# A change to a kernel

A Trainium2 kernel in Tile for eight cores. Each change is traced through the code before it is run; then its result is given, and at the end why.

## The inputs

From the reference program:

~~~python
D_MODEL = 1024
BATCH = 1
SEQ = 512
DEPTH = 2
GRID_W = 64
NA_HEADS = 8
NA_HEAD_DIM = 64
NA_WIN_ROWS = 8
NA_WIN_COLS = 16
NA_WIDTH = NA_HEADS * NA_HEAD_DIM
MLA_HEADS = 8
MLA_Q_RANK = 384
MLA_KV_RANK = 256
MLA_NOPE_DIM = 64
MLA_ROPE_DIM = 32
MLA_V_DIM = 64
MLA_WIDTH = MLA_HEADS * MLA_V_DIM
ROPE_BASE = 10000.0
Q_BLOCK = 128
N_EXPERTS = 16
EC_CAPACITY = 2
EXPERT_FF = 1024
PLE_DIM = 256
RMS_EPS = 1e-6
IN_SPLITS = [NA_WIDTH, NA_WIDTH, NA_WIDTH, MLA_Q_RANK, MLA_KV_RANK, MLA_ROPE_DIM, D_MODEL, D_MODEL]
IN_COLS = sum(IN_SPLITS)
IN_CUTS = [int(c) for c in np.cumsum(IN_SPLITS)[:-1]]
kernel_name = "hybrid_na_mla_ec_moe_encoder"
_drawn_inputs = setup_float32
def setup_float32(seed: int = 0) -> dict:
    key = jax.random.key(0)
    ks = jax.random.split(key, 24)
    def nrm(k, shape, scale):
        return jax.random.normal(k, shape, jnp.float32) * scale
    def gain(k, shape):
        return 1.0 + 0.01 * jax.random.normal(k, shape, jnp.float32)
    L, D = DEPTH, D_MODEL
    return {
        "x": nrm(ks[0], (BATCH, SEQ, D), 1.0),
        "p": nrm(ks[1], (DEPTH, BATCH, SEQ, PLE_DIM), 1.0),
        "norm_mix": gain(ks[2], (L, D)),
        "w_in": nrm(ks[3], (L, D, IN_COLS), D ** -0.5),
        "na_rpb": nrm(ks[4], (L, NA_HEADS, 2 * NA_WIN_ROWS - 1, 2 * NA_WIN_COLS - 1), 0.02),
        "mla_q_norm": gain(ks[5], (L, MLA_Q_RANK)),
        "mla_wq_up": nrm(ks[6], (L, MLA_Q_RANK, MLA_HEADS * (MLA_NOPE_DIM + MLA_ROPE_DIM)), MLA_Q_RANK ** -0.5),
        "mla_kv_norm": gain(ks[7], (L, MLA_KV_RANK)),
        "mla_wkv_up": nrm(ks[8], (L, MLA_KV_RANK, MLA_HEADS * (MLA_NOPE_DIM + MLA_V_DIM)), MLA_KV_RANK ** -0.5),
        "w_na_o": nrm(ks[9], (L, NA_WIDTH, D), NA_WIDTH ** -0.5),
        "w_mla_o": nrm(ks[10], (L, MLA_WIDTH, D), MLA_WIDTH ** -0.5),
        "w_out": nrm(ks[11], (L, D, D), D ** -0.5),
        "norm_moe": gain(ks[12], (L, D)),
        "w_router": nrm(ks[13], (L, D, N_EXPERTS), D ** -0.5),
        "moe_w1": nrm(ks[14], (L, N_EXPERTS, D, EXPERT_FF), D ** -0.5),
        "moe_w3": nrm(ks[15], (L, N_EXPERTS, D, EXPERT_FF), D ** -0.5),
        "moe_w2": nrm(ks[16], (L, N_EXPERTS, EXPERT_FF, D), EXPERT_FF ** -0.5),
        "norm_ple": gain(ks[17], (L, D)),
        "ple_gate_w": nrm(ks[18], (L, D, D), D ** -0.5),
        "ple_w": nrm(ks[19], (L, PLE_DIM, D), PLE_DIM ** -0.5),
        "norm_final": gain(ks[20], (D,)),
    }
def setup_float32(seed=0):
    import zlib
    import numpy as np
    out = dict(_drawn_inputs(seed))
    spreads = {}
    factors = {'norm_mix': 8.0,
     'na_rpb': 8.0,
     'mla_q_norm': 8.0,
     'mla_kv_norm': 8.0,
     'norm_moe': 4.176,
     'norm_ple': 185.445,
     'norm_final': 200.0}
    for name, (base, spread) in spreads.items():
        noise = np.random.default_rng([zlib.crc32(name.encode()), seed]).standard_normal(out[name].shape)
        drawn = base * np.exp(spread * noise) if base else spread * noise
        out[name] = __import__('jax').numpy.asarray(drawn.astype(out[name].dtype))
    for name, factor in factors.items():
        out[name] = (out[name] * factor).astype(out[name].dtype)
    return out
def setup_inputs():
    return {k: jnp.asarray(v).astype(jnp.bfloat16) for k, v in setup_float32(0).items()}
~~~

## The kernel

This version passes the check below. Parts that the changes do not touch are left out, as marked.

~~~python
import numpy as np
import ml_dtypes
import concourse.bass as bass
from concourse import mybir
BF = mybir.dt.bfloat16
F16 = mybir.dt.float16
F32 = mybir.dt.float32
A = mybir.AluOpType
AF = mybir.ActivationFunctionType
AX = mybir.AxisListType
CORES = ("core_a", "core_b", "hbm")
GROUP = [list(range(8))]
NEG = -30000.0
EPS = 1e-6
NT2 = 18
NW = 8
PIECES = ((0, 4), (4, 2), (6, 2))
PARTS = [slice(a, a + n) for a, n in PIECES]
E = mybir.EngineType
def input_shard_spec():
    return {
        "x": (None, CORES, None),
        "p": (None, None, CORES, None),
        "na_rpb": (None, CORES, None, None),
        "moe_w1": (None, CORES, None, None),
        "moe_w3": (None, CORES, None, None),
        "moe_w2": (None, CORES, None, None),
    }
def _win_start(c):
    return int(np.clip(c - 8, 0, 48))
BLK_START = [0, 8, 24, 32]
KIND_OF_BLK = [0, 1, 1, 2]
KIND_DELTA = [0, -8, -16]
def _tables():
# ... lines 35 to 72 left out
    t["rope"] = np.tile(rope, (1, 4, 1, 1))
    return t
def kernel(tc, ins, outs):
# ... lines 76 to 79 left out
    rpb_pad = nc.dram_tensor("rpb_pad", [2, 15, 64], BF, kind="Internal")
    out = outs[0]
    with tc.sbuf_pool(name="const", bufs=1) as cp, tc.sbuf_pool(name="wts", bufs=1) as wp, \
            tc.sbuf_pool(name="work", bufs=1) as sp, tc.psum_pool(name="ps", bufs=8) as pp, \
            tc.manual_schedule(engines={E.PE, E.Activation, E.DVE, E.Pool, E.SP}):
        def psum():
            return pp.tile([128, 512], F32, name="bank", tag="bank", bufs=6)
        def psum1():
            return pp.tile([128, 512], F32, name="gbank", tag="gbank", bufs=2)
        def t2(name, shape=(128, 8, 64), dt=F32):
            return sp.tile(list(shape), dt, name=name, tag="t2", bufs=NT2)
        ident = cp.tile([128, 128], F32, name="ident")
        identb = cp.tile([128, 128], BF, name="identb")
        identh = cp.tile([128, 128], F16, name="identh")
        misc = cp.tile([128, 128], F32, name="misc")
        thr = cp.tile([128, 15, 64], BF, name="thr")
        rope = cp.tile([128, 2, 64], F32, name="rope")
        ones = cp.tile([128, 128], F32, name="ones")
        bones = cp.tile([128, 128], F32, name="bones")
        id2 = cp.tile([128, 64], BF, name="id2")
# ... lines 100 to 103 left out
        g32 = cp.tile([128, 66], F32, name="g32")
        eps2 = cp.tile([64, 2], F32, name="eps2")
        mhalf = cp.tile([64, 2], F32, name="mhalf")
        wrout = cp.tile([128, 2, 8, 16], BF, name="wrout")
        rpbs = cp.tile([15, 2, 64], BF, name="rpbs")
        bias_t = [cp.tile([128, 3, 256], BF, name=f"bias{i}") for i in range(2)]
        gatew = cp.tile([1, 8], F32, name="gatew")
        nc.sync.dma_start(out=x_tok[:], in_=ins["x"][0, :, :])
        nc.scalar.dma_start(out=identb[:], in_=dram["identb"][:, :])
        nc.sync.dma_start(out=grow0[0:16, :], in_=ins["norm_mix"].rearrange("l (k p) -> (l k) p", p=128))
        nc.scalar.dma_start(out=grow0[16:22, :], in_=ins["mla_q_norm"].rearrange("l (k p) -> (l k) p", p=128))
        nc.scalar.dma_start(out=grow0[22:26, :], in_=ins["mla_kv_norm"].rearrange("l (k p) -> (l k) p", p=128))
        nc.sync.dma_start(out=ident[:], in_=dram["ident"][:, :])
        nc.vector.memset(ones[:], 1.0)
        nc.scalar.activation(gatew[0:1, 4:8], ones[0:1, 0:4], AF.Exp)
        gate_ins = [None]
        def gated(d):
            if gate_ins[0] is not None:
                tc.add_manual_dep(d.ins, gate_ins[0], mybir.DependencyInfo(mybir.DependencyClass.Sync, mybir.DependencyReason.DATA), reason="pace")
        def wchunk(name, src, tag="w", bufs=NW, shape=(128, 8, 512)):
            t = wp.tile(list(shape), BF, name=name, tag=tag, bufs=bufs)
            gated(nc.sync.dma_start(out=t[:], in_=src))
            return t
        W = [{}, {}]
        def kp(ap):
            return ap.rearrange("(k p) c -> p k c", p=128)
        def load_lat(l):
            w = W[l]
            win = kp(ins["w_in"][l])
            w["lat"] = wp.tile([128, 8, 704], BF, name=f"wlat{l}", tag="wlat", bufs=1)
            gated(nc.sync.dma_start(out=w["lat"][:, :, 0:672], in_=win[:, :, 1536:2208]))
        def load_up(l):
            w = W[l]
            up = wp.tile([128, 4352], BF, name=f"wup{l}", tag="wup", bufs=1)
            w["qup"] = up[:, 0:2304].rearrange("p (k c) -> p k c", k=3)
            w["kvup"] = up[:, 2304:4352].rearrange("p (k c) -> p k c", k=2)
            gated(nc.sync.dma_start(out=w["qup"], in_=kp(ins["mla_wq_up"][l])))
        def load_kvup(l):
            gated(nc.sync.dma_start(out=W[l]["kvup"], in_=kp(ins["mla_wkv_up"][l])))
        def load_nq(l):
            win = kp(ins["w_in"][l])
            W[l]["h"] = wp.tile([128, 8, 512], BF, name=f"wh{l}", tag="wh", bufs=1)
            for i, o in enumerate((0, 1024, 512)):
                gated(nc.sync.dma_start(out=W[l]["h"][:, :, 64 * i:64 * i + 64], in_=win[:, :, bass.ds(pid * 64 + o, 64)]))
        def load_g(l):
            win = kp(ins["w_in"][l])
            for i in range(2):
                gated(nc.sync.dma_start(out=W[l]["h"][:, :, 192 + 128 * i:320 + 128 * i], in_=win[:, :, bass.ds(pid * 128 + 2208 + 1024 * i, 128)]))
        def load_o(l):
            W[l]["oa"] = wchunk(f"woa{l}", kp(ins["w_na_o"][l]), shape=(128, 4, 1024))
            W[l]["ob"] = wchunk(f"wob{l}", kp(ins["w_mla_o"][l]), shape=(128, 4, 1024))
        def load_out(l, i):
            W[l].setdefault("out", []).append(wchunk(f"wout{l}_{i}", kp(ins["w_out"][l])[:, :, 512 * i:512 * i + 512]))
        def load_moe(l, e, names):
            d = W[l].setdefault(f"moe{e}", {})
            for n in names:
                src = kp(ins["moe_" + n][l, e])
                d[n] = [wchunk(f"{n}_{l}_{e}_{i}", src[:, :, 512 * i:512 * i + 512]) for i in range(2)]
        def load_w3(l, e, i):
            src = kp(ins["moe_w3"][l, e])
            W[l][f"moe{e}"].setdefault("w3", []).append(wchunk(f"w3_{l}_{e}_{i}", src[:, :, 512 * i:512 * i + 512]))
        def load_w2(l):
            W[l]["pw"] = []
            for k in range(2):
                t = t2(f"pw{l}_{k}", (128, 1024), BF)
                gated(nc.sync.dma_start(out=t[:], in_=ins["ple_w"][l, 128 * k:128 * k + 128, :]))
                W[l]["pw"].append(t)
            for e, i in ((0, 0), (1, 0), (0, 1), (1, 1)):
                src = kp(ins["moe_w2"][l, e])
                tag, bufs = {(0, 0): ("wlat", 1), (1, 0): ("wup", 1), (0, 1): ("wh", 1)}.get((e, i), ("w", NW))
                W[l][f"moe{e}"].setdefault("w2", []).append(wchunk(f"w2_{l}_{e}_{i}", src[:, :, 512 * i:512 * i + 512], tag=tag, bufs=bufs))
        def load_ple(l, i):
            W[l].setdefault("pg", []).append(wchunk(f"pg{l}_{i}", kp(ins["ple_gate_w"][l])[:, :, 512 * i:512 * i + 512]))
        nc.vector.memset(rpbs[:], 0.0)
        load_lat(0)
        load_nq(0)
        load_up(0)
        nc.sync.dma_start(out=rope[:], in_=dram["rope"][bass.ds(pid, 1), :, :, :].rearrange("o d t c -> (o d) t c"))
        nc.sync.dma_start(out=rpbs[:, :, 16:47], in_=ins["na_rpb"][:, 0, :, :].rearrange("l a b -> a l b"))
        nc.sync.dma_start(out=rpb_pad[:, :, :].rearrange("l a b -> a l b"), in_=rpbs[:])
        gts = []
        mask = t2("mask", (128, 3, 256), BF)
        onehot_t = sp.tile([120, 2, 8, 128], BF, name="onehot", tag="e4", bufs=3)
        onehot = [onehot_t[:, i] for i in range(2)]
        def load_consts():
            for ch in range(2):
                gated(nc.sync.dma_start(out=onehot[ch], in_=dram["onehot"][:, 1024 * ch:1024 * ch + 1024].rearrange("p (b c) -> p b c", b=8)))
            for l in range(2):
                gt = sp.tile([120, 2, 48], BF, name="gt", tag="gt", bufs=2)
                for ch in range(2):
                    src = bass.AP(rpb_pad[:, :, :].tensor, l * 960 + ch * 8, [[64, 15], [1, 8], [1, 48]])
                    gated(nc.sync.dma_start(out=gt[:, ch, :], in_=src))
                gts.append(gt)
                if l == 0:
                    gated(nc.sync.dma_start(out=mask[:], in_=dram["mask"][:, :].rearrange("p (a b) -> p a b", a=3)))
        def load_misc():
            for l in range(2):
                gated(nc.sync.dma_start(out=p_tok[:, l, :], in_=ins["p"][l, 0, :, :]))
            gated(nc.sync.dma_start(out=misc[:], in_=dram["misc"][:, :]))
            for l in range(2):
                gated(nc.sync.dma_start(out=wrout[:, l], in_=ins["w_router"][l].rearrange("(k p) e -> p k e", p=128)))
            gated(nc.sync.dma_start(out=grow[0:16, :], in_=ins["norm_moe"].rearrange("l (k p) -> (l k) p", p=128)))
            gated(nc.sync.dma_start(out=grow[16:32, :], in_=ins["norm_ple"].rearrange("l (k p) -> (l k) p", p=128)))
            gated(nc.sync.dma_start(out=grow[32:40, :], in_=ins["norm_final"].rearrange("(k p) -> k p", p=128)))
        nc.vector.memset(mhalf[:], -0.5)
        nc.vector.memset(eps2[:, 0:1], 384.0 * EPS)
# ... lines 210 to 217 left out
        warmsrc = cp.tile([128, 512], BF, name="warmsrc")
        nc.gpsimd.memset(warmsrc[:], 0.0)
        def warm(n):
            ps = psum()
            for _ in range(n):
                nc.tensor.matmul(ps[:], warmsrc[:, 0:128], warmsrc[:], start=True, stop=True)
        def split(src, shape, name, lo=True, scale=None):
            hi = sp.tile(shape, F16, name=name + "_hi", tag=name + "_hi")
            if scale is None:
                nc.scalar.copy(hi[:], src)
            else:
                nc.scalar.mul(hi[:], src, scale)
            if not lo:
                return [hi]
            lw = sp.tile(shape, F16, name=name + "_lo", tag=name + "_lo")
            if scale is None:
                nc.vector.tensor_sub(lw[:], src, hi[:])
            else:
                nc.vector.scalar_tensor_tensor(out=lw[:], in0=src, scalar=scale, in1=hi[:], op0=A.mult, op1=A.subtract)
            return [hi, lw]
        def col_rstd(reds, eps, name, between=None, after=None, fill=(2, 2)):
            n = len(reds)
            ps = psum()
            for i, r in enumerate(reds):
                for j, rk_ in enumerate(r):
                    nc.tensor.matmul(ps[0:64, i:i + 1], rk_, ones[:, 0:1], start=(j == 0), stop=(j == len(r) - 1))
                    if n == 1 and j == 3:
                        warm(1)
            sm = sp.tile([64, n], F32, name="sm" + name, tag=f"sm{n}", bufs=2)
            if n == 1:
                nc.vector.tensor_scalar(out=sm[:], in0=ps[0:64, 0:1], scalar1=eps, scalar2=None, op0=A.add)
            else:
                nc.vector.tensor_tensor(out=sm[:], in0=ps[0:64, 0:n], in1=eps, op=A.add)
            rsd = sp.tile([64, n], F32, name="rsd" + name, tag=f"rsd{n}", bufs=2)
            nc.gpsimd.tensor_tensor(out=rsd[:], in0=sm[:], in1=mhalf[:, 0:n], op=A.pow)
            if between is not None:
                between()
            elif after is not None:
                after((0,))
                warm(1)
            else:
                warm(fill[0])
            for i in range(n):
                nc.tensor.matmul(ps[:, 64 + 64 * i:128 + 64 * i], rsd[:, i:i + 1].to_broadcast([64, 128]), ident[0:64, 0:64], start=True, stop=True)
            if after is not None:
                after((1,))
            elif between is None:
                warm(fill[1])
            return ps[:, 64:64 + 64 * n]
        HV = (slice(0, 4), slice(4, 8))
        def rms_apply(xt, gain, lo=True, f32=False, after=None, parts=None, fill=(2, 3)):
            sq, xg, h = t2("sq"), t2("xg"), t2("h")
            for v in parts or HV:
                nc.scalar.activation(sq[:, v], xt[:, v], AF.Square)
            nc.gpsimd.tensor_tensor(out=xg[:], in0=xt[:], in1=gain.unsqueeze(2).to_broadcast([128, 8, 64]), op=A.mult)
            rs = col_rstd([[sq[:, k, :] for k in range(8)]], 1024.0 * EPS, "n", after=after, fill=fill)
            for v in HV:
                nc.vector.tensor_tensor(out=h[:, v], in0=xg[:, v], in1=rs.unsqueeze(1).to_broadcast([128, 4, 64]), op=A.mult)
            if f32:
                return h
            hi = sp.tile([128, 8, 64], F16, name="h_hi", tag="h_hi")
            for v in HV:
                nc.scalar.copy(hi[:, v], h[:, v])
            if not lo:
                return [hi]
            lw = sp.tile([128, 8, 64], F16, name="h_lo", tag="h_lo")
            for v in HV:
                nc.vector.tensor_sub(lw[:, v], h[:, v], hi[:, v])
            return [hi, lw]
        def accum(ps, pairs):
            n = len(pairs)
            for i, (lt, rt) in enumerate(pairs):
                nc.tensor.matmul(ps, lt, rt, start=(i == 0), stop=(i == n - 1))
        def mark():
            gate_ins[0] = nc.gpsimd.memset(gatew[0:1, 0:1], 0.0).ins.name
        def coll(outs):
            cm = tc.collective(replica_groups=GROUP, shared_outs=outs, sems=len(outs))
            return cm, cm.__enter__()
        def close(cm):
            cm.__exit__(None, None, None)
        warm(5)
        xt = sp.tile([128, 8, 64], F32, name="xt0", tag="xt", bufs=2)
        psx = pp.tile([128, 8, 64], BF, name="psx", tag="bank", bufs=6)
        for k in range(8):
            nc.tensor.transpose(psx[:, k, :], x_tok[:, k * 128:(k + 1) * 128], identb[0:64, 0:64])
        warm(4)
        nc.vector.tensor_copy(xt[:], psx[:])
        psg = pp.tile([128, 26], BF, name="psg", tag="bank", bufs=6)
        nc.tensor.transpose(psg[:], grow0[:], identb[0:26, 0:26])
        for a, b, sc in ((0, 16, 32.0), (16, 22, float(np.sqrt(384.0))), (22, 26, 16.0)):
            nc.vector.tensor_scalar(out=g32[:, a:b], in0=psg[:, a:b], scalar1=sc, scalar2=None, op0=A.mult)
        def gain(i, l):
            o = (0, 26, 42, 58)[i] + 8 * l
            return g32[:, o:o + 8]
        def prep_kr(l):
            lat = W[l]["lat"]
            krv = lat[:, :, 640:704].rearrange("p k (r g s d) -> p k r g s d", r=2, g=2, s=2)
            for s in range(2):
                nc.gpsimd.tensor_copy(krv[:, :, 1, :, s, :], krv[:, :, 0, :, 1 - s, :])
        def prep_qr(l):
            w = W[l]
            w["qr"] = sp.tile([128, 3, 8, 32], BF, name=f"wqr{l}", tag="wqr")
            qv = w["qup"].rearrange("p k (h c) -> p k h c", h=8)
            for s in range(2):
                for g in range(2):
                    o = 64 + 16 * g + 8 * (1 - s)
                    nc.gpsimd.tensor_copy(w["qr"][:, :, :, 16 * g + 8 * s:16 * g + 8 * s + 8], qv[:, :, :, o:o + 8])
        pT = cp.tile([128, 2, 2, 64], BF, name="pT")
        def bias_mm(kinds=(0, 1, 2)):
            if kinds[0] == 0:
                bias_ps.append([])
            for kind in kinds:
                ps = psum()
                o = 16 + KIND_DELTA[kind]
                for kr in range(8):
                    accum(ps[:, kr * 32:kr * 32 + 32], [(onehot[ch][:, kr, :], gts[len(bias_ps) - 1][:, ch, o:o + 32]) for ch in range(2)])
                bias_ps[-1].append(ps)
        def bias_add(l):
            for kind in range(3):
                nc.vector.tensor_add(bias_t[l][:, kind, :], bias_ps[l][kind][:, 0:256], mask[:, kind, :])
        bias_ps = []
        def late_setup():
            psg = pp.tile([128, 40], BF, name="psg", tag="bank", bufs=6)
            nc.tensor.transpose(psg[:], grow[:], identb[0:40, 0:40])
            nc.vector.tensor_scalar(out=g32[:, 26:66], in0=psg[:], scalar1=32.0, scalar2=None, op0=A.mult)
            psp = pp.tile([128, 2, 2, 64], BF, name="psp", tag="bank", bufs=6)
            for l in range(2):
                for k in range(2):
                    nc.tensor.transpose(psp[:, l, k, :], p_tok[:, l, k * 128:(k + 1) * 128], identb[0:64, 0:64])
            nc.vector.tensor_copy(pT[:], psp[:])
            nc.vector.tensor_scalar(out=thr[:, 7, :], in0=misc[:, 64:128], scalar1=-1.2e-38, scalar2=None, op0=A.mult)
        v8 = lambda ap: ap.rearrange("p (h t) -> p h t", h=8)
        for l in range(2):
# ... lines 351 to 353 left out
            hall = [sp.tile([128, 8, 8, 64], F16, name=f"hall{q}", tag="e8", bufs=4) for q in range(2)]
            PD = F32 if two else F16
            idp = ident if two else identh
            recv = [t2(f"recv{f}", (128, 8, 64), PD) for f in range(2)]
            cm, cc = coll([hall[0][:], hall[1][:], recv[0][:], recv[1][:]])
            hs = rms_apply(xt, gain(0, l), parts=PARTS if l else None, fill=(3, 3) if l else (4, 4))
            for q in range(2):
                cc.remote_dma_broadcast_einops(hall[q][:].rearrange("p r k t -> p r (k t)"), hs[q][:].rearrange("p k t -> p (k t)"), remote_sem=cc.sems[q], repeat="R p f -> S p R f")
            mark()
            if l == 0:
                load_kvup(0)
                load_g(0)
                load_consts()
                prep_kr(0)
            else:
                load_kvup(1)
                load_g(1)
                load_o(1)
            def proj(ps, wt, c0, c1):
                accum(ps, [(wt[:, k, c0:c1], t[:, k, :]) for t in hs for k in range(8)])
            send = [t2(f"send{f}", (128, 8, 64), PD) for f in range(2)]
            ps_lat = psum()
            for m in range(5):
                proj(ps_lat[:, m * 64:m * 64 + 64], w["lat"], m * 128, m * 128 + 128)
            ps_kr = psum()
            proj(ps_kr[64:128, 0:64], w["lat"], 640, 704)
            lsq = t2("lsq", (128, 5, 64))
            nc.scalar.activation(lsq[:].rearrange("p a b -> p (a b)"), ps_lat[:, 0:320], AF.Square)
            ps_qv, ps_k = psum(), psum()
            def qv(q, ks=range(8)):
                for k in ks:
                    nc.tensor.matmul(ps_qv[:], w["h"][:, k, 0:128], hall[q][:, :, k, :], start=(q == 0 and k == 0), stop=(q == 1 and k == 7))
            lx = t2("lx", (128, 5, 64))
            kt = sp.tile([128, 2, 64], F32, name="kt", tag="kt")
            C, Sn = rope[:, 0:1, :], rope[:, 1:2, :]
            def mid():
                for a, b, o in ((0, 3, 16 + 3 * l), (3, 5, 22 + 2 * l)):
                    nc.vector.tensor_tensor(out=lx[:, a:b], in0=ps_lat[:, a * 64:b * 64].rearrange("p (a b) -> p a b", a=b - a),
                                            in1=g32[:, o:o + b - a].unsqueeze(2).to_broadcast([128, b - a, 64]), op=A.mult)
                for b, (o, cs_) in enumerate(((64, C), (96, Sn))):
                    nc.vector.tensor_tensor(out=kt[64:96, b], in0=ps_kr[o:o + 32, 0:64], in1=cs_[o:o + 32, 0, :], op=A.mult)
                prep_qr(l)
                if l:
                    cc.wait_inc(cc.sems[0], 16, acquire=[hall[0][:]])
                    qv(0, range(4))
                else:
                    warm(4)
            lrs = col_rstd([[lsq[:, k, :] for k in range(3)], [lsq[:, k, :] for k in range(3, 5)]], eps2[:], "l", between=mid)
            if l:
                qv(0, range(4, 8))
# ... lines 404 to 413 left out
            for g in range(2):
                accum(ps_qr[:, g * 64:g * 64 + 64], [(w["qr"][:, k, 4 * g:4 * g + 4, :].rearrange("p a b -> p (a b)"), t[:, k, :]) for t in ls for k in range(3)])
            for hh in range(8):
                accum(ps_mq[0:96, hh * 64:hh * 64 + 64], [(w["qup"][:, k, hh * 96:hh * 96 + 96], t[:, k, :]) for t in ls for k in range(3)])
            for hh in range(8):
                accum(ps_kv[:, hh * 64:hh * 64 + 64], [(w["kvup"][:, k, hh * 128:hh * 128 + 128], t[:, 3 + k, :]) for t in ls for k in range(2)])
            rt = [t2(f"rt{i}") for i in range(2)]
            for j in range(4):
# ... lines 422 to 425 left out
            nc.vector.tensor_tensor(out=send[0][64:96], in0=rt[0][64:96], in1=rt[1][64:96], op=A.add)
            nc.vector.tensor_copy(send[0][96:128], v8(ps_kv[64:96, :]))
            nc.scalar.copy(send[1][0:64], v8(ps_kv[0:64, :]))
            nc.scalar.copy(send[1][96:128], v8(ps_kv[96:128, :]))
            for f in range(2):
                cc.remote_dma_broadcast_einops(recv[f][:], send[f][:], remote_sem=cc.sems[2 + f], rearrange="R p S c -> S p R c")
            mark()
            if l == 0:
                load_misc()
                load_o(0)
                load_out(0, 0)
                load_out(0, 1)
                load_moe(0, 0, ("w1",))
                load_w3(0, 0, 0)
            else:
                load_out(1, 0)
                load_out(1, 1)
                load_moe(1, 0, ("w1",))
            cc.wait_inc(cc.sems[1], 16, acquire=[hall[1][:]])
            qv(1)
            for k in range(8):
                for q in range(2):
                    nc.tensor.matmul(ps_k[64 * q:64 * q + 64, :], w["h"][:, k, 128:192], hall[q][:, :, k, :], start=(k == 0), stop=(k == 7))
            qn = t2("qn", (64, 4, 8, 16), PD)
            qm = t2("qm", (96, nh, 4, 8, 16), F16)
            km = t2("km", (96, 2, 512), F16) if two else None
            vb = [t2(f"vb{i}", (128, 2, 8, 32), PD) for i in range(2)]
            kl, kn = t2("kl", (64, 512)), t2("kn", (64, 8, 64), PD)
            nc.vector.tensor_scalar(out=qn[:], in0=ps_qv[0:64, :].rearrange("p (r j c) -> p j r c", r=8, j=4), scalar1=0.125, scalar2=None, op0=A.mult)
            for j in range(4):
# ... lines 456 to 462 left out
            tsend = sp.tile([128, 8, 2, 64], PD, name="tsend", tag="e4", bufs=3)
            trecv = sp.tile([128, 2, 8, 64], PD, name="trecv", tag="e4", bufs=3)
            ps_gate = {}
            def gate_mm(steps):
                for st in steps:
                    g, q, k = st // (8 * nh), (st // 8) % nh, st % 8
                    if st % (8 * nh) == 0:
                        ps_gate[g] = psum1()
                    nc.tensor.matmul(ps_gate[g][:], w["h"][:, k, 192 + 128 * g:320 + 128 * g], hall[q][:, :, k, :], start=(st % (8 * nh) == 0), stop=(st % (8 * nh) == 8 * nh - 1))
                    if st % (8 * nh) == 8 * nh - 1:
                        nc.scalar.activation(tsend[:, :, g, :], v8(ps_gate[g][:]), AF.Tanh, scale=0.5)
            S_ps, P_t, R_d, PT_t = {}, {}, {}, {}
            def att_S(i):
                ps = psum()
                S_ps[i] = ps
                if i < 4:
                    nc.tensor.matmul(ps[:, 0:256], qn[:, i].rearrange("p a b -> p (a b)"), kn[:, :, BLK_START[i]:BLK_START[i] + 32], start=True, stop=False)
                    nc.tensor.matmul(ps[:, 0:256], identb[:], bias_t[l][:, KIND_OF_BLK[i], :], start=False, stop=True)
                else:
                    accum(ps[:], [(qm[:, a, i - 4].rearrange("p a b -> p (a b)"), kms[b]) for a, b in ((0, 0), (0, 1), (1, 0)) if max(a, b) < nh])
                n = 256 if i < 4 else 512
                nm = sp.tile([128, 1], F32, name="nm", tag="nm", bufs=6)
                nc.vector.tensor_reduce(out=nm[:], in_=ps[:, 0:n], op=A.max, axis=AX.X, negate=True)
                pt = t2("P", (128, 512), PD)
                den = sp.tile([128, 1], F32, name="den", tag="den", bufs=6)
                nc.scalar.activation(pt[:, 0:n], ps[:, 0:n], AF.Exp, bias=nm[:], scale=1.0, accum_out=den[:])
                rd = sp.tile([128, 1], F32, name="rd", tag="rd", bufs=6)
                P_t[i], R_d[i] = pt, (rd, den)
            def att_T(i):
                n = 256 if i < 4 else 512
                ps_t = pp.tile([128, 512], PD, name="ps_t", tag="bank", bufs=6)
# ... lines 494 to 497 left out
                if two:
                    nc.scalar.copy(ptt[0][:, 0:n], ps_t[:, 0:n])
                    nc.vector.tensor_tensor(out=ptt[1][:, 0:n], in0=ps_t[:, 0:n], in1=ptt[0][:, 0:n], op=A.subtract)
                elif i in (0, 2, 6):
                    nc.scalar.copy(ptt[0][:, 0:n], ps_t[:, 0:n])
                else:
                    nc.vector.tensor_copy(ptt[0][:, 0:n], ps_t[:, 0:n])
                PT_t[i] = ptt
            def att_PV(i):
                ps_ov = psum()
                vs, o, n = (vn, 2 * i, 2) if i < 4 else (vm, 0, 4)
                accum(ps_ov[:, 0:64], [(PT_t[i][a][:, c * 128:c * 128 + 128], vs[b][:, o + c, :])
                                       for a, b in ((0, 0), (0, 1), (1, 0)) if max(a, b) < nh for c in range(n)])
                dst = osa[:, i] if i < 4 else osbm[:, i - 4]
                nc.vector.tensor_scalar(out=dst, in0=ps_ov[:, 0:64].unsqueeze(1).to_broadcast([128, 2, 64]), scalar1=R_d[i][0][:], scalar2=None, op0=A.mult)
            s2, osp = {}, {}
            def att_out(n, src):
                ps_ot = psum()
                for j in range(4):
                    nc.tensor.transpose(ps_ot[:, j * 128:j * 128 + 128], src[:, j].rearrange("p a b -> p (a b)"), ident[:])
                s2[n] = t2("send2" + n, dt=PD)
                nc.vector.tensor_copy(s2[n][:].rearrange("p r (j c) -> p r j c", j=4), ps_ot[:].rearrange("p (j r c) -> p r j c", j=4, r=8))
                cc.remote_dma_broadcast_einops(r2[n][:], s2[n][:], remote_sem=cc.sems["ab".index(n)], rearrange="R p S c -> S p R c")
            def o_split(n):
                hi = sp.tile([128, 4, 64], F16, name=f"o{n}_hi", tag=f"o{n}_hi")
                rv = r2[n][:].rearrange("p (a b) c -> p a b c", b=2)
                res = [hi]
                for b in range(2):
                    nc.scalar.copy(hi[64 * b:64 * b + 64], rv[64 * b:64 * b + 64, :, b, :])
                if two:
                    lo = sp.tile([128, 4, 64], F16, name=f"o{n}_lo", tag=f"o{n}_lo")
                    for b in range(2):
                        q_ = slice(64 * b, 64 * b + 64)
                        nc.vector.tensor_sub(lo[q_], rv[q_, :, b, :], hi[q_])
                    res.append(lo)
                return res
            gpos = [0]
            def gates(n):
                gate_mm(range(gpos[0], gpos[0] + n))
                gpos[0] += n
# ... lines 538 to 559 left out
            def v_copy(vs, ps):
                hi = vs[0][:].rearrange("p a b -> p (a b)")
                if two:
                    nc.scalar.copy(hi, ps[:])
                    nc.vector.tensor_tensor(out=vs[1][:].rearrange("p a b -> p (a b)"), in0=ps[:], in1=hi, op=A.subtract)
                else:
                    nc.vector.tensor_copy(hi, ps[:])
            for i in range(4):
                att_S(i)
                gates(2 if two else 1)
                if i == 1:
                    ps_vn = pp.tile([128, 512], PD, name="ps_vn", tag="bank", bufs=6)
# ... lines 572 to 574 left out
                if i == 2:
                    ps_vm = pp.tile([128, 256], PD, name="ps_vm", tag="bank", bufs=6)
# ... lines 577 to 592 left out
            att_PV(7)
            warm(1)
            att_out("b", osbm)
            warm(2 if two else 6)
            mark()
            for i, t in ((0, r2["a"]), (2, trecv), (1, r2["b"])):
                cc.wait_inc(cc.sems[i], 16, acquire=[t[:]])
            close(cm)
            nh = 1
            rec_h = [sp.tile([128, 8, 512], F16, name=f"rec_h{q}", tag="e8", bufs=4) for q in range(nh)]
            rec_c = sp.tile([128, 8, 1], F32, name="rec_c", tag="rec_c")
            cm, cc = coll([rec_c[:]] + [t[:] for t in rec_h])
            if l == 0:
                load_w3(0, 0, 1)
                load_moe(0, 1, ("w1",))
                load_w3(0, 1, 0)
            else:
                load_w3(1, 0, 0)
                load_w3(1, 0, 1)
                load_moe(1, 1, ("w1",))
            osp["a"] = o_split("a")
            if l == 0:
                late_setup()
            warm(1)
            def y_mm(n, ps, half):
                for m in range(4 * half, 4 * half + 4):
                    accum(ps[:, m * 64:m * 64 + 64], [(w["o" + n][:, k, m * 128:m * 128 + 128], t[:, k, :]) for t in osp[n] for k in range(4)])
            ps_y = psum()
            for half in range(2):
                y_mm("a", ps_y, half)
            osp["b"] = o_split("b")
            ma, mb, mg = t2("ma", (128, 512)), t2("mb", (128, 512)), t2("mg", (128, 512))
            nc.vector.scalar_tensor_tensor(out=ma[:], in0=trecv[:, 0].rearrange("p r c -> p (r c)"), scalar=1.0, in1=ps_y[:], op0=A.add, op1=A.mult)
            ms = [sp.tile([128, 512], F16, name=f"m_{q}", tag=f"m_{q}") for q in range(2 if two else 1)]
            ps_y = [psum(), psum()]
            for half in range(2):
# ... lines 629 to 633 left out
                if two:
                    nc.vector.scalar_tensor_tensor(out=ms[1][:, c], in0=mg[:, c], scalar=0.5, in1=ms[0][:, c], op0=A.mult, op1=A.subtract)
            warm(2)
            x1 = sp.tile([128, 8, 64], F32, name="x1", tag="xt", bufs=2)
            ps_x = [psum(), psum()]
# ... lines 639 to 645 left out
            for q_, v in enumerate(HV):
                nc.vector.tensor_tensor(out=x1[:, v], in0=xt[:, v], in1=ps_x[q_][:, 0:256].rearrange("p (k t) -> p k t", k=4), op=A.add)
            h2s = rms_apply(x1, gain(1, l), fill=(3, 4))
            ps_r = psum()
            pr = [(t, k) for t in h2s for k in range(8)]
# ... lines 651 to 653 left out
            rm = sp.tile([128, 1], F32, name="rm", tag="rm")
            nc.vector.tensor_reduce(out=rm[:], in_=ps_r[:, 0:16], op=A.max, axis=AX.X, negate=True)
            re = sp.tile([128, 16], F32, name="re", tag="re")
            rsum = sp.tile([128, 1], F32, name="rsum", tag="rsum")
            nc.scalar.activation(re[:], ps_r[:, 0:16], AF.Exp, bias=rm[:], scale=1.0, accum_out=rsum[:])
            rr = sp.tile([128, 1], F32, name="rr", tag="rr")
# ... lines 660 to 662 left out
            for q in range(nh):
                ps = psum()
                for k in range(4):
                    for b in (0, 64):
                        nc.tensor.matmul(ps[b:b + 64, k * 128:k * 128 + 128], h2s[q][:, k + b // 16, :], identh[:], start=True, stop=True)
                ps_h.append(ps)
            nc.scalar.copy(send_h[:, 0, :], ps_h[0][:])
            ac = sp.tile([128, 8, 1], F32, name="ac", tag="ac")
            nc.vector.tensor_scalar(out=ac[0:64, :, 0], in0=re[0:64, 0:16:2], scalar1=rr[0:64], scalar2=None, op0=A.mult)
            nc.vector.tensor_scalar(out=ac[64:128, :, 0], in0=re[64:128, 1:16:2], scalar1=rr[64:128], scalar2=None, op0=A.mult)
            if nh > 1:
                nc.vector.tensor_copy(send_h[:, 1, :], ps_h[1][:])
            cc.remote_dma_broadcast_einops(rec_c[:], ac[:], remote_sem=cc.sems[0], rearrange="R p S c -> S p R c")
            for q in range(nh):
                cc.remote_dma_broadcast_einops(rec_h[q][:], send_h[:, q, :], remote_sem=cc.sems[1 + q], repeat="R p f -> S p R f")
            mark()
            cc.wait_inc(cc.sems[0], 16, acquire=[rec_c[:]])
            cm1, cc1 = cm, cc
            if l == 0:
                load_w3(0, 1, 1)
                load_w2(0)
                load_ple(0, 0)
                load_ple(0, 1)
            else:
                load_w3(1, 1, 0)
                load_w3(1, 1, 1)
                load_w2(1)
                load_ple(1, 0)
            rs_ = [sp.tile([128, 8 * nh * 4 * 64], F16, name=f"rs{i}", tag="e8", bufs=4) for i in range(4)]
            def pieces(a, b):
                vs = [a[:].rearrange("p (r h m c) -> p r h m c", r=8, h=nh, m=4)]
                for i in range(2):
                    vs.append(b[:, i * 1024 * nh:(i + 1) * 1024 * nh].rearrange("p (r h m c) -> p r h m c", r=8, h=nh, m=2))
                return vs
            colv = rec_c[:, :, 0]
            dg = [t2(f"dg{q}", (128, 4, 64)) for q in range(2)]
            ps_b = psum()
            warm(7)
            for q in range(2):
                v = slice(4 * q, 4 * q + 4)
                nc.vector.tensor_tensor(out=dg[q][:], in0=id2[:].unsqueeze(1).to_broadcast([128, 4, 64]), in1=colv[:, v].unsqueeze(2).to_broadcast([128, 4, 64]), op=A.mult)
            for q in range(2):
                nc.tensor.matmul(ps_b[:, 256 * q:256 * q + 256], bones[:], dg[q][:].rearrange("p a b -> p (a b)"), start=True, stop=True)
            warm(5)
            rowb = ps_b[:].rearrange("p (a b) -> p a b", a=8)
            rank = sp.tile([128, 8], F32, name="rank", tag="rank")
            junk = sp.tile([128, 8, 64], BF, name="junk", tag="junk")
            disp = t2("disp", (128, 8, 2, 64), F16)
            ps_g = [psum(), psum()]
            rk = sp.tile([128, 4, 2, 2], F32, name="rk", tag="rk")
            def disp_g(g):
                nc.vector.tensor_tensor(out=disp[:, 2 * g:2 * g + 2], in0=misc[:, 0:64].unsqueeze(1).unsqueeze(1).to_broadcast([128, 2, 2, 64]),
                                        in1=rk[:, g].rearrange("p e r -> p r e").unsqueeze(3).to_broadcast([128, 2, 2, 64]), op=A.is_equal)
            def gather(g):
                for r in (2 * g, 2 * g + 1):
                    for q in range(nh):
                        for k in range(4):
                            for b in (0, 64):
                                nc.tensor.matmul(ps_g[b // 64][:, k * 128:k * 128 + 128], rec_h[q][b:b + 64, r, k * 128:k * 128 + 128],
                                                 disp[b:b + 64, r].rearrange("p a b -> p (a b)"), start=(r == 0 and q == 0 and k == 0), stop=(r == 5 and q == nh - 1 and k == 3))
            def count(r):
                nc.vector.scalar_tensor_tensor(out=junk[:], in0=rowb, scalar=rec_c[:, r, :], in1=thr[:, 7 - r:15 - r, :],
                                               op0=A.subtract, op1=A.is_gt, accum_out=rank[:, r:r + 1])
# ... lines 726 to 732 left out
            def count_own(r):
                nc.vector.scalar_tensor_tensor(out=jb[r][:, r, :], in0=rowb[:, r, :], scalar=rec_c[:, r, :], in1=thr[:, 7, :], op0=A.subtract, op1=A.is_gt)
            def count_sum(r):
                nc.scalar.activation(junk2[:], jb[r][:], AF.Copy, accum_out=rank[:, r:r + 1])
            def sel(g):
                ps_rk = psum()
                for e in range(2):
                    for b in (0, 64):
                        nc.tensor.matmul(ps_rk[b:b + 64, 2 * e:2 * e + 2], ident[:, 64 * e:64 * e + 64], rank[:, 2 * g:2 * g + 2], start=True, stop=True)
                nc.scalar.copy(rk[:, g].rearrange("p a b -> p (a b)"), ps_rk[:, 0:4])
# ... lines 743 to 750 left out
            sel(0)
            warm(2)
            count_own(7)
            count_own(6)
# ... lines 755 to 761 left out
            sel(1)
            warm(3)
            count(4)
            disp_g(1)
# ... lines 766 to 779 left out
            ps_c = pp.tile([128, 8, 64], F16, name="ps_c", tag="bank", bufs=6)
            for r in range(8):
                nc.tensor.transpose(ps_c[:, r, :], disp[0:64, r].rearrange("p a b -> p (a b)"), identh[0:64, 0:64])
            comb = sp.tile([128, 512], F16, name="comb", tag="comb")
            nc.scalar.copy(comb[:], ps_c[:].rearrange("p a b -> p (a b)"))
            val = sp.tile([128, 1], F32, name="val", tag="val")
# ... lines 786 to 788 left out
            for e in range(2):
# ... lines 790 to 792 left out
                for n in ("w1", "w3"):
                    for m in range(8):
                        ps = pb["w1"] if n == "w1" else ps3[m // 4]
                        c0 = (m % 4) * 128
                        accum(ps[:, m * 64:m * 64 + 64], [(w[f"moe{e}"][n][m // 4][:, k, c0:c0 + 128], t[:, k, 64 * e:64 * e + 64]) for t in xs for k in range(8)])
                th = t2("th", (128, 512))
                gg = t2("gg", (128, 512))
                gq = [sp.tile([128, 512], F16, name=f"g{e}_{q}", tag=(("h_hi", "h_lo"), ("m_0", "m_1"))[e][q]) for q in range(nh)]
                for half in range(2):
                    c = slice(256 * half, 256 * half + 256)
                    nc.scalar.activation(th[:, c], pb["w1"][:, c], AF.Tanh, scale=0.5)
                    nc.vector.scalar_tensor_tensor(out=th[:, c], in0=th[:, c], scalar=1.0, in1=pb["w1"][:, c], op0=A.add, op1=A.mult)
                for half in range(2):
                    c = slice(256 * half, 256 * half + 256)
                    nc.vector.tensor_tensor(out=gg[:, c], in0=th[:, c], in1=ps3[half][:, c], op=A.mult)
                    nc.scalar.mul(gq[0][:, c], gg[:, c], 0.5)
                    if nh > 1:
                        nc.vector.scalar_tensor_tensor(out=gq[1][:, c], in0=gg[:, c], scalar=0.5, in1=gq[0][:, c], op0=A.mult, op1=A.subtract)
                gs.append(gq)
            ps_z = [psum(), psum()]
            zsteps = [(k, q) for q in range(nh) for k in range(8)]
            def z_mm(n, i0, i1):
                for i in range(i0, i1):
                    k, q = zsteps[i]
                    for e in range(2):
                        nc.tensor.matmul(ps_z[n][64 * e:64 * e + 64, :], gs[e][q][:, k * 64:k * 64 + 64], w[f"moe{e}"]["w2"][n][:, k, :],
                                         start=(i == 0), stop=(i == len(zsteps) - 1))
            ys = [t2(f"ys{q}", (128, 1024), F16) for q in range(nh)]
            x2 = sp.tile([128, 8, 64], F32, name="x2", tag="xt", bufs=2)
            def z_out(n):
                c = slice(512 * n, 512 * n + 512)
                nc.scalar.activation(ys[0][:, c], ps_z[n][:], AF.Copy, scale=val[:])
                if nh > 1:
                    nc.vector.scalar_tensor_tensor(out=ys[1][:, c], in0=ps_z[n][:], scalar=val[:], in1=ys[0][:, c], op0=A.mult, op1=A.subtract)
            def combine(i):
# ... lines 828 to 833 left out
                for m in range(nm_):
                    pv = pss[m][:].rearrange("p (r c) -> p r c", r=8)
                    if nh > 1:
                        nc.scalar.copy(s4[i][:, :, 0, m, :], pv)
                        nc.vector.tensor_tensor(out=s4[i][:, :, 1, m, :], in0=pv, in1=s4[i][:, :, 0, m, :], op=A.subtract)
                    elif m % 2:
                        nc.scalar.copy(s4[i][:, :, 0, m, :], pv)
                    else:
# ... lines 842 to 853 left out
            if l == 0:
                bias_mm()
                bias_add(1)
            else:
                load_ple(l, 1)
            for i in range(len(PIECES)):
                cc.wait_inc(cc.sems[i], 16, acquire=[r4[i]])
            close(cm)
            if l == 0:
                load_lat(1)
                load_nq(1)
                load_up(1)
            ps_pw = psum1()
            for m in range(8):
                accum(ps_pw[:, m * 64:m * 64 + 64], [(w["pw"][k][:, m * 128:m * 128 + 128], pT[:, l, k, :]) for k in range(2)])
            for i, (m0, nm_) in enumerate(PIECES):
                ps = psum()
                accum(ps[:, 0:64 * nm_], [(identh[:], r4[i][:, r, q].rearrange("p m c -> p (m c)")) for r in range(8) for q in range(nh)])
                nc.vector.tensor_tensor(out=x2[:, m0:m0 + nm_], in0=x1[:, m0:m0 + nm_], in1=ps[:, 0:64 * nm_].rearrange("p (m c) -> p m c", m=nm_), op=A.add)
            h3s = rms_apply(x2, gain(2, l), lo=False, parts=PARTS)
            if l == 0:
                prep_kr(1)
            tp = t2("tp", (128, 512))
            x3 = sp.tile([128, 8, 64], F32, name="x3", tag="xt", bufs=2)
            for m0, nm_ in PIECES:
                c, v = slice(64 * m0, 64 * m0 + 64 * nm_), slice(m0, m0 + nm_)
                ps_pg = psum()
                for m in range(nm_):
                    c0 = (m0 + m) % 4 * 128
                    accum(ps_pg[:, m * 64:m * 64 + 64], [(w["pg"][m0 // 4][:, k, c0:c0 + 128], t[:, k, :]) for t in h3s for k in range(8)])
                nc.scalar.activation(tp[:, c], ps_pg[:, 0:64 * nm_], AF.Tanh, scale=0.5)
                nc.vector.scalar_tensor_tensor(out=tp[:, c], in0=tp[:, c], scalar=1.0, in1=ps_pw[:, c], op0=A.add, op1=A.mult)
                nc.vector.scalar_tensor_tensor(out=x3[:, v].rearrange("p a b -> p (a b)"), in0=tp[:, c], scalar=0.5, in1=x2[:, v].rearrange("p a b -> p (a b)"), op0=A.mult, op1=A.add)
            xt = x3
            warm(3)
        every = [sp.tile([64, 8, 512], BF, name=f"every{n}", tag="e8", bufs=4) for n in range(2)]
        ev = [every[n // 2][:, :, 256 * (n % 2):256 * (n % 2) + 256] for n in range(4)]
# ... lines 891 to 893 left out
        pst = [psum(), psum()]
        for v in PARTS:
            n = v.stop - v.start
            nc.scalar.activation(sq[:, v], xt[:, v], AF.Square)
            nc.gpsimd.tensor_tensor(out=xg[:, v], in0=xt[:, v], in1=gain(3, 0)[:, v].unsqueeze(2).to_broadcast([128, n, 64]), op=A.mult)
            for k in range(v.start, v.stop):
                nc.tensor.matmul(ps[0:64, 0:1], sq[:, k, :], ones[:, 0:1], start=(k == 0), stop=(k == 7))
# ... lines 901 to 903 left out
        sm = sp.tile([64, 1], F32, name="smf", tag="sm1", bufs=2)
        nc.vector.tensor_scalar(out=sm[:], in0=ps[0:64, 0:1], scalar1=1024.0 * EPS, scalar2=None, op0=A.add)
        rsd = sp.tile([64, 1], F32, name="rsdf", tag="rsd1", bufs=2)
        nc.gpsimd.tensor_tensor(out=rsd[:], in0=sm[:], in1=mhalf[:, 0:1], op=A.pow)
        fin = [t2(f"fin{n}", (64, 256), BF) for n in range(4)]
        for n in range(4):
            src = pst[n // 2][0:64, 256 * (n % 2):256 * (n % 2) + 256]
            if n < 2:
                nc.scalar.activation(fin[n][:], src, AF.Copy, scale=rsd[:])
            else:
                nc.vector.tensor_scalar(out=fin[n][:], in0=src, scalar1=rsd[:], scalar2=None, op0=A.mult)
        for n in range(4):
            cc.remote_dma_broadcast_einops(ev[n], fin[n][:], remote_sem=cc.sems[n], repeat="R p f -> S p R f")
# ... lines 917 to 922 left out
~~~

## The check

Each version is built for the chip and then run in the instruction-level simulator with its race detector on. The run must end, and the outputs must be finite and agree with the reference within bounds. A version can fail by a data race, a semaphore race, a deadlock, NaN or inf, wrong values, a read of memory that it has not written, or a refusal by the build. The simulator fills memory that was never written with NaN and refuses most reads of bytes that still belong to an earlier tile. Tile gives a tile its slot at its first write; tiles of one tag take their slots in the order in which the code first writes them, while other ready work may be reordered; a deadlock over slots is found when the kernel is built. The race detector takes semaphore waits and drains, with what follows from them, as order. Queue order serves between TensorE's matmuls and transposes, except in the row-tile case below; on another engine it does not order a compute instruction's write after an earlier compute instruction's read, whatever the distance. It also counts as data races, when nothing orders them, two engines on one PSUM bank and 32-partition quadrant, reads included; two matmuls from different row tiles of one tiling mode into one bank and quadrant; and two Pool instructions in which different Q7 cores both read or both write the same 16 partitions, the cores being counted from each operand's start partition. A wait on an engine's compute instruction covers its earlier compute instructions. Most reads of SBUF or PSUM bytes last written under another tensor's name are refused, padding included.

## Change 1, to the kernel above

~~~diff
--- before.py
+++ after.py
@@ -154,20 +154,19 @@
             W[l]["ob"] = wchunk(f"wob{l}", kp(ins["w_mla_o"][l]), shape=(128, 4, 1024))
         def load_out(l, i):
             W[l].setdefault("out", []).append(wchunk(f"wout{l}_{i}", kp(ins["w_out"][l])[:, :, 512 * i:512 * i + 512]))
-        def load_moe(l, e, names):
-            d = W[l].setdefault(f"moe{e}", {})
-            for n in names:
-                src = kp(ins["moe_" + n][l, e])
-                d[n] = [wchunk(f"{n}_{l}_{e}_{i}", src[:, :, 512 * i:512 * i + 512]) for i in range(2)]
+        def load_w1(l, e, i):
+            src = kp(ins["moe_w1"][l, e])
+            W[l].setdefault(f"moe{e}", {}).setdefault("w1", []).append(wchunk(f"w1_{l}_{e}_{i}", src[:, :, 512 * i:512 * i + 512]))
         def load_w3(l, e, i):
             src = kp(ins["moe_w3"][l, e])
-            W[l][f"moe{e}"].setdefault("w3", []).append(wchunk(f"w3_{l}_{e}_{i}", src[:, :, 512 * i:512 * i + 512]))
-        def load_w2(l):
+            W[l].setdefault(f"moe{e}", {}).setdefault("w3", []).append(wchunk(f"w3_{l}_{e}_{i}", src[:, :, 512 * i:512 * i + 512]))
+        def load_pw(l):
             W[l]["pw"] = []
             for k in range(2):
                 t = t2(f"pw{l}_{k}", (128, 1024), BF)
                 gated(nc.sync.dma_start(out=t[:], in_=ins["ple_w"][l, 128 * k:128 * k + 128, :]))
                 W[l]["pw"].append(t)
+        def load_w2(l):
             for e, i in ((0, 0), (1, 0), (0, 1), (1, 1)):
                 src = kp(ins["moe_w2"][l, e])
                 tag, bufs = {(0, 0): ("wlat", 1), (1, 0): ("wup", 1), (0, 1): ("wh", 1)}.get((e, i), ("w", NW))
@@ -253,15 +252,13 @@
             if between is not None:
                 between()
             elif after is not None:
-                after((0,))
+                after()
                 warm(1)
             else:
                 warm(fill[0])
             for i in range(n):
                 nc.tensor.matmul(ps[:, 64 + 64 * i:128 + 64 * i], rsd[:, i:i + 1].to_broadcast([64, 128]), ident[0:64, 0:64], start=True, stop=True)
-            if after is not None:
-                after((1,))
-            elif between is None:
+            if between is None:
                 warm(fill[1])
             return ps[:, 64:64 + 64 * n]
         HV = (slice(0, 4), slice(4, 8))
@@ -366,8 +363,6 @@
                 load_consts()
                 prep_kr(0)
             else:
-                load_kvup(1)
-                load_g(1)
                 load_o(1)
             def proj(ps, wt, c0, c1):
                 accum(ps, [(wt[:, k, c0:c1], t[:, k, :]) for t in hs for k in range(8)])
@@ -435,12 +430,13 @@
                 load_o(0)
                 load_out(0, 0)
                 load_out(0, 1)
-                load_moe(0, 0, ("w1",))
+                load_w1(0, 0, 0)
+                load_w1(0, 0, 1)
                 load_w3(0, 0, 0)
             else:
                 load_out(1, 0)
                 load_out(1, 1)
-                load_moe(1, 0, ("w1",))
+                load_w1(1, 0, 0)
             cc.wait_inc(cc.sems[1], 16, acquire=[hall[1][:]])
             qv(1)
             for k in range(8):
@@ -604,12 +600,14 @@
             cm, cc = coll([rec_c[:]] + [t[:] for t in rec_h])
             if l == 0:
                 load_w3(0, 0, 1)
-                load_moe(0, 1, ("w1",))
+                load_w1(0, 1, 0)
+                load_w1(0, 1, 1)
                 load_w3(0, 1, 0)
             else:
+                load_w1(1, 0, 1)
                 load_w3(1, 0, 0)
                 load_w3(1, 0, 1)
-                load_moe(1, 1, ("w1",))
+                load_w1(1, 1, 0)
             osp["a"] = o_split("a")
             if l == 0:
                 late_setup()
@@ -680,13 +678,16 @@
             cm1, cc1 = cm, cc
             if l == 0:
                 load_w3(0, 1, 1)
+                load_pw(0)
                 load_w2(0)
                 load_ple(0, 0)
                 load_ple(0, 1)
             else:
+                load_w1(1, 1, 1)
                 load_w3(1, 1, 0)
                 load_w3(1, 1, 1)
                 load_w2(1)
+                load_pw(1)
                 load_ple(1, 0)
             rs_ = [sp.tile([128, 8 * nh * 4 * 64], F16, name=f"rs{i}", tag="e8", bufs=4) for i in range(4)]
             def pieces(a, b):
@@ -703,7 +704,7 @@
                 nc.vector.tensor_tensor(out=dg[q][:], in0=id2[:].unsqueeze(1).to_broadcast([128, 4, 64]), in1=colv[:, v].unsqueeze(2).to_broadcast([128, 4, 64]), op=A.mult)
             for q in range(2):
                 nc.tensor.matmul(ps_b[:, 256 * q:256 * q + 256], bones[:], dg[q][:].rearrange("p a b -> p (a b)"), start=True, stop=True)
-            warm(5)
+            warm(8)
             rowb = ps_b[:].rearrange("p (a b) -> p a b", a=8)
             rank = sp.tile([128, 8], F32, name="rank", tag="rank")
             junk = sp.tile([128, 8, 64], BF, name="junk", tag="junk")
@@ -863,14 +864,17 @@
                 load_lat(1)
                 load_nq(1)
                 load_up(1)
+                load_kvup(1)
+                load_g(1)
             ps_pw = psum1()
-            for m in range(8):
-                accum(ps_pw[:, m * 64:m * 64 + 64], [(w["pw"][k][:, m * 128:m * 128 + 128], pT[:, l, k, :]) for k in range(2)])
+            def pw_mm():
+                for m in range(8):
+                    accum(ps_pw[:, m * 64:m * 64 + 64], [(w["pw"][k][:, m * 128:m * 128 + 128], pT[:, l, k, :]) for k in range(2)])
             for i, (m0, nm_) in enumerate(PIECES):
                 ps = psum()
                 accum(ps[:, 0:64 * nm_], [(identh[:], r4[i][:, r, q].rearrange("p m c -> p (m c)")) for r in range(8) for q in range(nh)])
                 nc.vector.tensor_tensor(out=x2[:, m0:m0 + nm_], in0=x1[:, m0:m0 + nm_], in1=ps[:, 0:64 * nm_].rearrange("p (m c) -> p m c", m=nm_), op=A.add)
-            h3s = rms_apply(x2, gain(2, l), lo=False, parts=PARTS)
+            h3s = rms_apply(x2, gain(2, l), lo=False, parts=PARTS, after=pw_mm)
             if l == 0:
                 prep_kr(1)
             tp = t2("tp", (128, 512))
~~~

### Trace

**Step 1. The diff, hunk by hunk.**
- `load_moe` becomes `load_w1(l, e, i)`: one tag-`w` tile [128, 8, 512] BF per call. `load_w3` gains `setdefault`.
- `load_w2` splits: `load_pw` writes two tag-`t2` tiles (128, 1024) BF; `load_w2` keeps four chunks on tags `wlat`, `wup`, `wh`, `w`.
- `col_rstd`: `after()` is called once, before the broadcast matmuls.
- Layer 1 start loses `load_kvup(1)` and `load_g(1)`; they go to the end of layer 0, after `load_up(1)`.
- The w1 loads are spread over the three load points.
- Third load point: layer 0 runs `load_pw(0)` then `load_w2(0)`; layer 1 runs `load_w2(1)` then `load_pw(1)`.
- `warm(5)` becomes `warm(8)`.
- The `ps_pw` matmuls move into `pw_mm`, passed as `after`.

**Step 2. Do the w1 and w3 lists keep their halves?** Layer 0: `load_w1(0,0,0)`, `(0,0,1)`, later `(0,1,0)`, `(0,1,1)`. Layer 1: `(1,0,0)`, then `(1,0,1)`, `(1,1,0)`, then `(1,1,1)`. Each list gets index 0 then index 1, two entries, and is read as `[n][m // 4]` with m 0..7. Each is complete before the expert loop in code. The dictionary exists through `setdefault`. Values stay right.

**Step 3. Tag `w`, eight slots, first-write order.** Layer 0: oa 1, ob 2, out 3 and 4, w1e0 5 and 6, w3e0 7 and 8, w1e1 9 and 10, w3e1 11 and 12, w2(1,1) 13, pg 14 and 15. Layer 1: oa 16, ob 17, out 18 and 19, w1e0 20 and 21, w3e0 22 and 23, w1e1 24 and 25, w3e1 26 and 27, w2(1,1) 28, pg 29 and 30. The order equals the old one, so this tag alone adds no cycle.

**Step 4. The moved kvup and g loads.** `load_up(1)` sets `W[1]["kvup"]` and `load_nq(1)` sets `W[1]["h"]`, both just before. The g loads write columns 192:448 of `wh1`; the nq loads write 0:192, so they are disjoint. The earlier holders of `wup` and `wh` are w2(1,0) and w2(0,1) of layer 0, last read by `z_mm`. First reads are in layer 1. Each DMA is tracked, so this closes at the tracked write to the same tile.

**Step 5. `pw_mm` as `after`.** `rms_apply` hands `after` to `col_rstd`, which calls `after()` with no argument; `pw_mm` takes none. `ps_pw = psum1()` has tag `gbank` with two slots; the gate banks were evacuated by Tanh into `tsend` much earlier. `pT` comes from `late_setup`. The matmuls come before the `ps_pw[:, c]` reads in the PLE loop. Its own bank is separate from the `ps` of `col_rstd`. In `rms_apply`, `sq` and `xg` now take t2 slots while the two `pw` tiles are live; most attention tiles are long released, so 18 slots leave room on the printed lines.

**Step 6. `warm(8)`.** Three more matmuls into a fresh bank, all with `start=True`, all on TensorE. Nothing reads them. Closed.

**Step 7. Layer 0, third load point: does SP block something on t2?** SP order is w3 (12), pw0, pw1, then w2 (0,0), (1,0), (0,1), (1,1). Chunk 12 needs chunk 4, `wout0_1`, gone after the output projection. The pw tiles get t2 slots at once. Chunk 13 then waits for chunk 5, w1 of expert 0, released in the expert loop. While SP stands there, `dg` follows pw in the t2 order and pw is already written. The dispatch proceeds, the expert loop reads chunk 5, and SP moves on. Closed by `load_pw(0)` standing ahead of `load_w2(0)`.

**Step 8. Layer 1, same point, reversed.** SP order is chunks 25, 26, 27, then w2(0,0) on `wlat`, (1,0) on `wup`, (0,1) on `wh`, then (1,1) as chunk 28, and only then pw0 and pw1. Chunks 25 to 27 take the slots of 17 to 19 (`ob`, `out0`, `out1`), read before the router. After that the eight slots hold 20 to 27, all w1 and w3 tiles. Their first and only readers are `accum(... w[f"moe{e}"][n][m // 4] ...)` in the expert loop. Chunk 28 therefore has no slot until an expert matmul has run.

**Step 9. Can the expert matmul run without pw?** It reads `xs`, produced from the gather, which needs `disp`, `rk`, `rank`, `ps_b` and finally `dg[q]`. `dg` is `t2(f"dg{q}")`, and `disp` is also a t2 tile. In code, pw1_0 and pw1_1 are first written before `dg0`, and tiles of one tag are first written in code order. So `dg0` cannot receive its slot until the pw DMAs are placed, even with free t2 slots. Those DMAs are on SP behind chunk 28, and `manual_schedule` lists `E.SP`, so the queue keeps the written order.

**Step 10. The cycle.** Chunk 28 waits for the release of a tile among 20 to 27. That release waits for the expert matmuls, which wait for `dg`. `dg` waits for pw(1), and pw(1) waits behind chunk 28 on SP. In the previous version pw preceded the w2 chunks in both layers, so the cycle was absent. The link could only fail if pw could overtake on SP.

**Step 11. Weighing.** The data paths of steps 2, 4, 5 and 6 are sound. The omitted lines of the gather and expert input do not alter that `dg` feeds `ps_b`. The forecast is a deadlock over slots in layer 1, found when the kernel is built, from `load_w2(1)` ahead of `load_pw(1)`.

Verdict before the run: it deadlocks (chance of passing: 13 in 100).

### Result

The version deadlocked.

~~~text
concourse.bass_interp.DeadlockException: Deadlock detected!
Tile w2_1_1_1_3031 (needed by I-3032, InstDMACopy from kernel.py::125) is waiting for a slot of tag 'w' of pool 'wts' (bufs=8); all of that tag's slots are held by w1_1_0_0_2465, w1_1_0_1_2756, w1_1_1_0_2762, w1_1_1_1_3019, w3_1_0_0_2758, w3_1_0_1_2760, w3_1_1_0_3021, w3_1_1_1_3023.
If the tiles on a line above must be live at the same time, raise bufs= for their tag or give some of them another tag.
Core 0, ins I-3034, InstDMACopy from kernel.py::167 deadlocked waiting for instruction I-3032, InstDMACopy from kernel.py::125 to start in instruction I-3034
Core 0, ins I-3036, InstDMACopy from kernel.py::167 deadlocked waiting for instruction I-3034, InstDMACopy from kernel.py::167 to start in instruction I-3036
Core 0, ins I-3038, InstDMACopy from kernel.py::125 deadlocked waiting for instruction I-3032, InstDMACopy from kernel.py::125 to start in instruction I-3038
Core 0, ins I-3038, InstDMACopy from kernel.py::125 deadlocked waiting for instruction I-3036, InstDMACopy from kernel.py::167 to start in instruction I-3038
Core 0, ins I-3054, InstTensorTensor from kernel.py::704 deadlocked waiting for instruction I-3036, InstDMACopy from kernel.py::167 to start in instruction I-3054
Core 0, ins I-3055, InstTensorTensor from kernel.py::704 deadlocked waiting for instruction I-3054, InstTensorTensor from kernel.py::704 to start in instruction I-3055
Core 0, ins I-3056, InstMatmult from kernel.py::706 deadlocked waiting for instruction I-3054, InstTensorTensor from kernel.py::704 to complete in instruction I-3056
Core 0, ins I-3057, InstMatmult from kernel.py::706 deadlocked waiting for instruction I-3055, InstTensorTensor from kernel.py::704 to complete in instruction I-3057
Core 0, ins I-3057, InstMatmult from kernel.py::706 deadlocked waiting for instruction I-3056, InstMatmult from kernel.py::706 to start in instruction I-3057
[cut]
~~~

## Trying a fix

Steps 8 to 10 found this fault. Chunk 28 is w2_1_1_1_3031, loaded by I-3032; I-3034 and I-3036 are the pw loads behind it, and I-3054 is the first dg. The eight holders are the w1 and w3 tiles. Both pw loads must precede that chunk.

~~~diff
--- before.py
+++ after.py
@@ -687,6 +687,6 @@
                 load_w3(1, 1, 0)
                 load_w3(1, 1, 1)
+                load_pw(1)
                 load_w2(1)
-                load_pw(1)
                 load_ple(1, 0)
             rs_ = [sp.tile([128, 8 * nh * 4 * 64], F16, name=f"rs{i}", tag="e8", bufs=4) for i in range(4)]
~~~

With both pw tiles written before chunk 28, dg no longer waits for a tag w slot, so the expert matmuls can run and release one. Tag w keeps its order, and layer 0 already uses this arrangement. The remaining risk is the later pw_mm, which keeps the two pw tiles live while sq and xg take t2 slots, but layer 0 does the same. Left-out lines add a little doubt. Chance of passing: 93 in 100.

The patched version passed the check.

The run confirms that, with `load_pw(1)` ahead of `load_w2(1)`, the ring is gone and the rest of the change passes; it was not run on a chip. The patch cures the fault and gives up layer 1's late `pw` load. "Both pw loads must precede that chunk" is too strong: giving `pw` a tag whose later first writes the experts do not need would also open the ring.

## Why change 1 failed

The rule that decides the case comes from the check's text: tiles of one tag are first written in code order. It makes a free slot in `t2` useless to a later tile while an earlier one has not been placed. Before the change `load_w2` itself wrote both `pw` tiles ahead of its four chunks, in both layers, so neither layer's `pw` writes stood behind a chunk that needed the slot of one of that same layer's expert tiles.

On a chip. The build stops while the instructions are being ordered, so no program exists and nothing reaches a chip.

The trace in hindsight. The forecast was right, and by the real cause. Steps 8 to 10 decided it, and they hold. A recount of step 3 gives 15 tag-`w` tiles per layer, so chunk 28 follows 20 to 27 as stated.

Step 5's "18 slots leave room on the printed lines" was an estimate, not a count; the printed part of the message names no shortage in `t2`, and the patched version passed with those slots. The patched version keeps the moved `kvup` and `g` loads, `pw_mm` and `warm(8)`, and they pass this check together; no run tested one of them alone. The path from gather to `xs` rests partly on left-out lines.

To carry over. When a load is moved behind another on a queue kept in written order, check whether the slot that the load in front waits for can be freed only by work that needs the moved tile itself or a later first write in its tag, even if that tag has free slots.
